# A change to a kernel

A Trainium2 kernel in raw Bass. Each change is traced through the code before it is run; then its result is given, and at the end why.

## The inputs

From the reference program:

~~~python
D_MODEL = 1024
BATCH = 1
SEQ = 256
DEPTH = 1
DEC_BATCH = 8
DEC_SEQ = 1
PAST_LEN = 256
PAGE_SIZE = 128
HEAD_DIM = 64
N_HEADS = D_MODEL // HEAD_DIM
ATTN_WIDTH = N_HEADS * HEAD_DIM
ROT_DIM = HEAD_DIM // 4
ROPE_THETA = 500000.0
MOBA_BLOCK = 256
MOBA_TOPK = 3
Q_CHUNK = 64
SSM_HEAD_DIM = 64
SSM_WIDTH = D_MODEL
SSM_HEADS = SSM_WIDTH // SSM_HEAD_DIM
SSM_GROUPS = 2
D_STATE = 128
CONV_W = 4
SSD_CHUNK = 128
CONV_DIM = SSM_WIDTH + 2 * SSM_GROUPS * D_STATE
MIX_WIDTH = ATTN_WIDTH + SSM_WIDTH
IN_COLS = 3 * ATTN_WIDTH + SSM_WIDTH + CONV_DIM + SSM_HEADS
PEER_HEADS = 8
PEER_NKEYS = 128
PEER_EXPERTS = PEER_NKEYS * PEER_NKEYS
PEER_QDIM = 256
PEER_TOPK = 16
PEER_CHUNK = 256
EPS = 1e-6
NEG_INF = -1e30
kernel_name = 'hybrid_moba_ssd_peer_step'
~~~

The reference program's inputs, by name, type and shape:

~~~text
x_prompt: float32 [1, 256, 1024]
x_sample: float32 [8, 1, 1024]
cache_k: float32 [1, 20, 128, 16, 64]
cache_v: float32 [1, 20, 128, 16, 64]
page_table: int32 [8, 2]
state_conv: float32 [1, 8, 3, 1536]
state_ssm: float32 [1, 8, 16, 64, 128]
g_mix: float32 [1, 1024]
w_in: float32 [1, 1024, 5648]
conv_w: float32 [1, 4, 1536]
conv_b: float32 [1, 1536]
dt_bias: float32 [1, 16]
a_log: float32 [1, 16]
d_skip: float32 [1, 16]
g_attn: float32 [1, 1024]
g_ssd: float32 [1, 1024]
w_out: float32 [1, 2048, 1024]
g_ffn: float32 [1, 1024]
peer_wq: float32 [1, 1024, 2048]
peer_keys: float32 [1, 8, 2, 128, 128]
peer_u: float32 [1, 16384, 1024]
peer_v: float32 [1, 16384, 1024]
g_final: float32 [1024]
~~~

## The kernel

This version passes the check below. Parts that the changes do not touch are left out, as marked.

~~~python
import math
from contextlib import ExitStack
import numpy as np
import concourse.bass as bass
from concourse import mybir
ALU = mybir.AluOpType
ACT = mybir.ActivationFunctionType
F32 = mybir.dt.float32
F32R = mybir.dt.float32r
BF16 = mybir.dt.bfloat16
U32 = mybir.dt.uint32
I32 = mybir.dt.int32
AX_X = mybir.AxisListType.X
P = 128
D = 1024
KD = D // P
TP = 256
NB = 8
NT = TP + NB
TT = TP // P
# ... lines 21 to 26 left out
ROT = HD // 4
# ... lines 28 to 33 left out
PROJ = 4 * KD + CONV_CH
MIXC = 2 * KD
PH = 8
NKEY = 128
TOPK = 16
RING = 4
HS, NS = 4, 6
N_IN, N_OUT, N_Q = PROJ, KD * MIXC // KD, 2 * PH
# ... lines 42 to 44 left out
GRP = 4
NG = NKEY // GRP
PIECE = 4 * P
RAW = 8
HL = 4
# ... lines 50 to 68 left out
def constants():
# ... lines 70 to 72 left out
    half = ROT // 2
# ... lines 74 to 95 left out
def build(nc, t):
    ctx = ExitStack()
    with ctx:
        def sb(name, shape, dt=F32, where=ctx):
            return where.enter_context(nc.sbuf_tensor(name, shape, dt))
        def ps(name, where, shape=(P, 512)):
            return where.enter_context(nc.psum_tensor(name, list(shape), F32))
        stage_sems = []
        def sem(name):
# ... lines 105 to 114 left out
        ring = sb("ring", [P, RING, KD, P])
        res = sb("res", [P, KD, NT])
        rffn = sb("rffn", [P, NT])
# ... lines 118 to 121 left out
        ring_full = [lasting(f"ring_full{s}") for s in range(RING)]
        ring_used = [lasting(f"ring_used{s}") for s in range(RING)]
        def chain(eng, name):
            s, n = sem(name), [0]
# ... lines 126 to 131 left out
        def chain_loop(eng, s, base):
            n = [0]
            def link(*ins):
                for x in ins:
                    x.then_inc(s, 1)
                n[0] += len(ins)
                eng.wait_ge(s, base + n[0])
            return link
# ... lines 140 to 150 stand in the diff
            cmx[:, at - C_LAST:at - C_LAST + n]
            for at, n in ((C_ROPC, NT), (C_ROPS, NT), (C_AM, 3 * P), (C_CM, P), (C_HM, NH), (C_SB, NB)))
        mix = sb("mix", [P, MIXC, NT], where=st)
        with ExitStack() as early:
# ... lines 155 to 163 left out
        xn = sb("xn", [P, KD, NT], where=st)
# ... lines 165 to 233 left out
        x_in = [sem(f"x_in{n}") for n in range(4)]
        (cst_in, par_in, wdt_in, cmx_in, sel_in, old_in, ptab_in) = map(sem, (
            "cst_in", "par_in", "wdt_in", "cmx_in", "sel_in", "old_in", "ptab_in"))
        squared, summed, var1, root1, normed, pj_copied = map(sem, ("squared", "summed", "var1", "root1", "normed", "pj_copied"))
        dt_ready, dt_a, dt_b, dt_c, dt_d, dec_in, dd_exp, te_in, te_out, acs_ready, tok_ready, tok_copied = map(sem, (
            "dt_ready", "dt_a", "dt_b", "dt_c", "dt_d", "dec_in", "dd_exp", "te_in", "te_out", "acs_ready", "tok_ready",
            "tok_copied"))
        conv_done, silu_done, convs_done, silus_done, cb_ready, cb_copied, dd_done, dds_done, xdt_done, bc_ready, bc_copied, bc_kept, bc_in = map(
            sem, ("conv_done", "silu_done", "convs_done", "silus_done", "cb_ready", "cb_copied", "dd_done", "dds_done",
                  "xdt_done", "bc_ready", "bc_copied", "bc_kept", "bc_in"))
        hs_full = [sem(f"hs_full{s}") for s in range(HS)]
        hs_out = [sem(f"hs_out{s}") for s in range(HS)]
        decayed, fed, st_done, ys_done = map(sem, ("decayed", "fed", "st_done", "ys_done"))
        acs_kept, bcx_in, x_turned, x_copied, xw_ready, d_ready, eb_ready, e_ready, w_ready, hb_ready, h0_copied, h1_done, y_ready, y_done = map(
            sem, ("acs_kept", "bcx_in", "x_turned", "x_copied", "xw_ready", "d_ready", "eb_ready", "e_ready", "w_ready", "hb_ready",
                  "h0_copied", "h1_done", "y_ready", "y_done"))
        sw_free, qk_ready, s_ready, maxed, expd, p_ready, p_turned, pt_copied, o_ready, o_copied = map(sem, (
            "sw_free", "qk_ready", "s_ready", "maxed", "expd", "p_ready", "p_turned", "pt_copied", "o_ready",
            "o_copied"))
        page_full = [sem(f"page_full{s}") for s in range(NS)]
        (page_used, picked, zeroed, q_spread, own_ready, own_copied, max6, exp6, p6_ready, sel6_in, pt6_ready, pts_ready,
         v6_ready, v6_masked, o6_ready, att_s) = map(sem, (
             "page_used", "picked", "zeroed", "q_spread", "own_ready", "own_copied", "max6", "exp6", "p6_ready", "sel6_in",
             "pt6_ready", "pts_ready", "v6_ready", "v6_masked", "o6_ready", "att_s"))
        sums_read, k_kept, o_hi, o_lo, o_used, mix_hi, mix_lo = map(sem, (
            "sums_read", "k_kept", "out_hi", "out_lo", "out_used", "mix_hi", "mix_lo"))
        raw_o = ring[:].rearrange("p s k n -> p (s k n)").rearrange("p (r n) -> p r n", r=RAW)
        (z_done, gated, sq_s, sum_s, var_s, root_s, mixed_s, sq_p, sum_p, var_p, root_p, mixed_p, sq_l, sum_l, var_l, root_l,
         mixed_l, res_done) = map(sem, (
# ... lines 263 to 267 left out
        with nc.Block() as block:
            @block.sync
            def _(sp):
                for n in range(4):
                    sp.dma_start(res[:, 2 * n:2 * n + 2], t["x"][:, 2 * n:2 * n + 2]).then_inc(x_in[n], 16)
                def tile(i):
                    s = i % RING
                    sp.wait_ge(ring_used[s], i // RING + 1)
                    sp.dma_start(ring[:, s], t["w_ring"][i].rearrange("p (a b) -> p a b", a=KD)).then_inc(ring_full[s], 16)
# ... lines 277 to 350 left out
                sp.wait_ge(pj_copied, N_IN)
# ... lines 352 to 354 left out
                for i in range(N_IN + RING, N_IN + N_OUT + RING):
                    sp.wait_ge(o_lo, 2 * (i - N_IN - RING) + 2)
                    sp.dma_start(ring[:, i % RING], t["w_ring"][i].rearrange("p (a b) -> p a b", a=KD)).then_inc(ring_full[i % RING], 16)
# ... lines 358 to 397 left out
            def _(pe):
# ... lines 399 to 409 left out
                def tile(i):
                    s = i % RING
                    pe.wait_ge(ring_full[s], 16 * (i // RING) + 16)
# ... lines 413 to 416 left out
                    mm.then_inc(ring_used[s], 1)
# ... lines 418 to 590 left out
                pe.wait_ge(pj_copied, N_IN)
# ... lines 592 to 610 left out
            def _(act):
# ... lines 612 to 621 left out
                def copy(i):
                    at = CT[i] if i < CONV_CH else (Q0, K0, V0, Z0)[(i - CONV_CH) % 4] + (i - CONV_CH) // 4
                    act.wait_ge(ring_used[i % RING], i // RING + 2)
                    nc.scalar.copy(proj[:, at, :], pj[i % 2][:, 0:NT]).then_inc(pj_copied, 1)
# ... lines 626 to 648 left out
                def probs_out(c):
                    for j in range(2):
                        act.wait_ge(p_turned, 2 * c + j + 1)
                        nc.scalar.copy(pt[:, j], hd[j][:, 0:3 * P]).then_inc(pt_copied, 1)
                def attended(c):
                    for j in range(2):
                        r = slice(j * HD, (j + 1) * HD)
                        act.wait_ge(o_ready, 2 * c + j + 1)
                        nc.scalar.copy(mix[r, c, 0:TP], hd[j][r, 0:TP]).then_inc(o_copied, 1)
# ... lines 658 to 678 left out
                for i in range(6, CONV_CH):
                    copy(i)
                    silu(i - 1)
                    if i == 7:
                        act.wait_ge(bc_ready, 1)
                        nc.scalar.copy(brow.rearrange("b a n -> b (a n)"), hd[0][0:NB]).then_inc(bc_copied, 1)
                silu(CONV_CH - 1)
                silu_samples(1)
                for c in range(KD):
# ... lines 688 to 696 left out
                    nc.scalar.copy(h0[:], xbp[:, TP:TP + P]).then_inc(h0_copied, 1)
# ... lines 698 to 709 left out
                act.wait_ge(pj_copied, N_IN)
# ... lines 711 to 719 left out
                act.wait_ge(ring_used[(N_IN - 1) % RING], (N_IN - 1) // RING + 2)
# ... lines 721 to 727 left out
                def out_high(first, end):
                    for n in range(first, end):
                        s = n // 2 % RING
                        act.wait_ge(ring_full[s], 16 * ((N_IN + n // 2) // RING) + 16)
                        if n >= HL:
                            act.wait_ge(o_used, n - HL + 1)
                        nc.scalar.copy(wo[:, n % HL, 0], raw_o[:, n % RAW]).then_inc(o_hi, 1)
                act.wait_ge(k_kept, 16)
                for n in range(2):
                    act.wait_ge(mixed_s, 4 * n + 4)
                    nc.scalar.copy(mixr[:, 0, KD + 4 * n:KD + 4 * n + 4], mix[:, KD + 4 * n:KD + 4 * n + 4]).then_inc(mix_hi, 1)
                act.wait_ge(pt6_ready, 1)
                out_high(0, HL)
                for n in range(2):
                    act.wait_ge(mixed_p, 4 * n + 4)
                    nc.scalar.copy(mixr[:, 0, 4 * n:4 * n + 4, 0:TP], mix[:, 4 * n:4 * n + 4, 0:TP]).then_inc(mix_hi, 1)
# ... lines 744 to 751 left out
                nc.scalar.copy(mixr[:, 0, 0:KD, TP:NT], mix[:, 0:KD, TP:NT]).then_inc(mix_hi, 1)
                out_high(12, 2 * N_OUT)
            @block.vector
            def _(dve):
                own = sem("c_own")
# ... lines 757 to 824 left out
                for k in range(TT):
                    last = acs[:, (k + 1) * P - 1:(k + 1) * P]
                    nc.vector.tensor_scalar(x[:, k * P:(k + 1) * P], acs[:, k * P:(k + 1) * P], last, -1.0,
                                            ALU.subtract, ALU.mult).then_inc(te_in, 1)
# ... lines 829 to 842 left out
                for k in range(TT):
                    at = k * GROUPS * P
                    nc.vector.tensor_tensor(cb[:, k], bcp[:, at:at + GROUPS * P].rearrange("p (g t) -> p g t", g=GROUPS),
                                            cmask.unsqueeze(1).broadcast_to([P, GROUPS, P]), ALU.mult).then_inc(cb_copied, 1)
# ... lines 847 to 1031 left out
                link(nc.vector.tensor_tensor(tmp6, mix[:, 0:KD, TP:NT], par[:, P_GAT:P_GAT + KD].unsqueeze(2).broadcast_to([P, KD, NB]),
                                             ALU.mult))
                dve.wait_ge(root_l, 1)
                nc.vector.tensor_tensor(mix[:, 0:KD, TP:NT], tmp6, rr[:, 0, TP:NT].unsqueeze(1).broadcast_to([P, KD, NB]), ALU.mult
                                        ).then_inc(mixed_l, 1)
                dve.wait_ge(mixed_l, 1)
                mix_low(4, slice(0, KD), slice(TP, NT))
# ... lines 1039 to 1042 left out
                dve.wait_ge(res_done, KD)
        st.close()
        recycle()
        N_U = NPIECE // 2
# ... lines 1047 to 1053 stand in the diff
            bv = sb("bv", [P, 2, TG, BW], where=s8)
            bkey = sb("bkey", [P, BR, BW // BR + 2], where=s8)
            gtmp = sb("gtmp", [P, 2, TP], where=s8)
            warm = sb("warm", [P, 1], where=s8)
            xst = sb("xst", [NB, D], where=s8)
            eidx = sb("eidx", [P, NB], I32, where=s8)
            hdot = sb("hdot", [P, 2, NB], where=s8)
            wz = sb("wz", [P, NB, NB], where=s8)
            ss = sb("ss", [P, TILES, 2], where=s8)
            rs10 = sb("rs10", [P, TILES], where=s8)
            head = acts[:].rearrange("p r n -> p (r n)")
# ... lines 1065 to 1068 left out
            tail = acts[:, R0:NKEY].rearrange("p r n -> p (r n)")
            spot = [0]
            def view(*shape):
                n = math.prod(shape)
                at = spot[0]
                spot[0] += n
                assert spot[0] <= LATE * TP
                names = "abcde"[:len(shape)]
                flat = tail[:, at:at + n]
                if len(shape) == 1:
                    return flat
                return flat.rearrange(f"p ({' '.join(names)}) -> p {' '.join(names)}", **dict(zip(names[1:], shape[1:])))
            xn = view(KD, NT)
            keys = view(2 * PH, NKEY)
            qst = view(RING, NT)
            scp = view(2 * PH, TT, NKEY)
            scs = view(2 * PH, NKEY)
            scs2 = view(2, NKEY)
            rest = view(TT, 2, NKEY)
            cand = view(TT, 2, TOPK * TOPK)
            sv = view(TT, 2, TOPK)
            siu = view(TT, 2, PH + 1, TOPK).bitcast(U32)
            bests = view(TT, PH + 1, TOPK)
            bis = view(TT, PH + 1, TOPK).bitcast(U32)
            ab = view(2, TT, PH + 1, TOPK).bitcast(U32)
            abf = view(2, TT, PH + 1, TOPK)
# ... lines 1095 to 1101 stand in the diff
            raw = ring[:].rearrange("p (a s) k n -> p (a s k n)", a=1).rearrange("p (r n) -> p r n", r=RAW)
            bank = [ps(f"bank{i}", s8) for i in range(8)]
            qb, scb, tb = bank[4:8], bank[2:4], bank[4:6]
            s8b, stb = bank[0], bank[1]
            ub, rb, acc, smp = bank[0:2], bank[2:4], bank[4:8], bank[0:2]
            akey = bank[7][:, 0:P]
            sib = [part(bank[6], 0, 2, PH + 1, TOPK), part(bank[7], P, 2, PH + 1, TOPK)]
            scaled, sq8_done, sum8, var8, root8, sumt, srep_done, roott = map(sem, (
                "scaled", "sq8_done", "sum8", "var8", "root8", "sumt", "srep_done", "roott"))
            (keys_in, cleared, xn_done, x_split, sm_moved, found_done, exp8, sub8, g_done, back, turned8,
             ig_done, key_laid) = map(sem, (
                 "keys_in", "cleared", "xn_done", "x_split", "sm_moved", "found_done", "exp8", "sub8",
                 "g_done", "back", "turned8", "ig_done", "key_laid"))
            (xst_ready, xst_done, eidx_done, dot_done, gelu_s, wz_zero, wz_done, smp_done, gfin_in, acc_done, sq10, var10, root10,
# ... lines 1116 to 1121 stand in the diff
            raw_full = [sem(f"raw_full{i}") for i in range(RAW)]
            (hi_done, lo_done, used, gelu_done, g_b, g_mm, g_out, g_kept, row_done, wg_hi, wg_done) = map(sem, (
                "hi_done", "lo_done", "piece_used", "gelu_done", "g_b", "g_mm", "g_out", "g_kept", "row_done", "wg_hi", "wg_done"))
            rows_in = [sem(f"rows_in{b}") for b in range(NB)]
            x_in8 = [sem(f"x_in8{b}") for b in range(2)]
            LO_P = [r for r in range(RAW) if r not in LO_V]
            base, freed = (N_IN + N_OUT) // RING, N_IN // RING
            order = [("q", 0), ("q", 1), ("s", 0), ("q", 2), ("s", 1), ("q", 3), ("s", 2), ("s", 3)]
            with nc.Block() as block:
# ... lines 1131 to 1143 stand in the diff
                    for h in range(PH):
                        sp.dma_start(scs2[h * NB:(h + 1) * NB], scs[0:NB, 2 * h:2 * h + 2]).then_inc(sm_moved, 16)
                    def stream(first, end):
                        with sp.Fori(first, end) as i:
                            for r in range(RAW):
                                sp.wait_ge(lo_done, i * RAW + (r - RAW + 1))
                                sp.dma_start(raw[:, r], t["uv"][i * RAW + r]).then_inc(raw_full[r], 16)
# ... lines 1151 to 1153 left out
                    for h in range(PH):
                        sp.dma_start(fsm[:, :, h], found[h * NB:(h + 1) * NB, :, 0, PH]).then_inc(back, 16)
                    stream(R0 // 4 - 1, N_U // RAW)
                    def v_piece(g, r):
                        return t["v_rows"][bass.ds(g * GRP + r // 2, 1)].rearrange("a p n -> p (a n)")[:, r % 2 * (D // 2):(r % 2 + 1) * (D // 2)]
                    for r in range(RAW):
                        sp.wait_ge(lo_done, N_U - RAW + r + 1)
                        sp.dma_start(raw[:, r], v_piece(0, r)).then_inc(raw_full[r], 16)
                    def v_stream(first, end):
                        with sp.Fori(first, end) as i:
                            for r in range(RAW):
# ... lines 1165 to 1168 left out
                                sp.dma_start(raw[:, r], v_piece(i, r)).then_inc(raw_full[r], 16)
# ... lines 1170 to 1173 left out
                    for b in range(NB):
                        if b == 0:
                            sp.wait_ge(wg_done, GRP * GS)
                            sp.wait_ge(wg_hi, GRP * GS)
# ... lines 1178 to 1180 left out
                        sp.dma_start(xb[:, b % 2], t["x_rows"][b:b + 1].broadcast_to([P, D])).then_inc(x_in8[b % 2], 16)
# ... lines 1182 to 1186 left out
                    for n in range(2 * TT + 2):
                        k, half = (TT, n) if n < 2 else ((n - 2) // 2, n % 2)
                        rows = NB if k == TT else P
                        sp.wait_ge(y_done, n + 1)
                        store(sp, t["y_out"][k * P:k * P + rows, half * (D // 2):(half + 1) * (D // 2)],
                              y10[0:rows, k, half * (D // 2):(half + 1) * (D // 2)])
                    sp.wait_ge(out_done, 16 * outs[0])
                @block.gpsimd
                def _(pool):
                    def low(piece, r):
                        pool.wait_ge(hi_done, piece + 1)
                        nc.gpsimd.tensor_tensor(hl[:, r % HL, 1], raw[:, r], hl[:, r % HL, 0].bitcast(F32),
                                                ALU.subtract).then_inc(lo_done, 1)
                    def v_lows(first, end):
                        with pool.Fori(first, end) as i:
                            for r in LO_P:
                                low(i * RAW + (N_U + r), r)
# ... lines 1204 to 1209 stand in the diff
                    v_lows(0, GS)
                    pool.wait_ge(wg_done, GRP * GS)
                    pool.wait_ge(wg_hi, GRP * GS)
                    pool.wait_ge(eidx_done, 1)
                    for g in range(GS, GS + NB // 2):
                        for r in LO_P:
                            low(g * RAW + (N_U + r), r)
# ... lines 1217 to 1219 left out
                    for g in range(GV, GV + NB // 2):
                        for r in LO_P:
                            low(g * RAW + (N_U + r), r)
# ... lines 1223 to 1228 left out
                def _(pe):
                    opened(pe, *sc_ready)
                    def square_sums():
                        pe.wait_ge(sq8_done, KD)
                        for k in range(KD):
# ... lines 1234 to 1240 stand in the diff
                                                ).then_inc(xst_ready, 1)
                    def scales_by_token():
                        pe.wait_ge(root8, 1)
                        pe.wait_ge(srep_done, 1)
                        for n in range(TT + 1):
# ... lines 1246 to 1261 stand in the diff
                                pe.wait_ge(q_copied[s], i + 2)
                                pe.wait_ge(sc_copied[b], i * 4 + (2 * (s // 2) + 1))
                                for k in range(TILES):
                                    n = min(P, NT - k * P)
                                    mm = nc.tensor.matmul(scb[b][0:n, k * P:(k + 1) * P], qst[:, s, k * P:k * P + n],
                                                          keys[:, i * RING + s, :], start=True, stop=True)
                                mm.then_inc(sc_ready[b], 1)
                            if i == 0 and (kind, s) == ("q", 1):
                                square_sums()
                            if i == 2 and (kind, s) == ("q", 1):
                                scales_by_token()
                            if i == 3 and (kind, s) == ("q", 1):
                                turn_samples()
                    def up(turn, j, wait=True):
# ... lines 1276 to 1278 left out
                        for a in range(2):
                            r = 2 * j + a
                            pe.wait_ge(hi_done, turn * RAW + (r + 1))
                            for n, (m, x) in enumerate(((0, 0), (0, 1), (1, 0))):
                                if m == 1:
# ... lines 1284 to 1290 stand in the diff
                        if m >= 2:
                            pe.wait_ge(g_kept, m - 1)
                        pe.wait_ge(g_b, m + 1)
# ... lines 1294 to 1297 left out
                    def down(g, p, last=False):
                        for s in range(GRP):
                            pe.wait_ge(wg_done, g * GRP + (s + 1))
                            for half in range(2):
                                r = 2 * s + half
                                if last and s == GRP - 1:
                                    break
                                pe.wait_ge(hi_done, g * RAW + (N_U + r + 1))
# ... lines 1306 to 1315 left out
                    def last_chunk(p):
# ... lines 1317 to 1320 left out
                        for k in range(TT):
                            for half in range(2):
                                for a, m in ((0, 0), (1, 0), (0, 1)):
                                    mm = nc.tensor.matmul(acc[2 * k + half][:], split[:, p, 2 * s + a, k * P:(k + 1) * P],
                                                          hl[:, (2 * s + half) % HL, m], start=False, stop=(m == 1))
# ... lines 1326 to 1330 left out
                    def samples():
# ... lines 1332 to 1334 left out
                        for b in range(NB):
                            pe.wait_ge(rows_in[b], 32)
                            for half in range(2):
# ... lines 1338 to 1344 stand in the diff
                        up(0, j, wait=j > 1)
                    with pe.Fori(1, R0 // 4) as i:
                        for j in range(4):
# ... lines 1348 to 1350 left out
                    pe.wait_ge(back, 16 * PH)
                    for n in range(3):
                        if n == 2:
                            pe.wait_ge(ig_done, 1)
                        for k in range(TT):
                            nc.tensor.transpose(tb[n % 2][:, k * P:(k + 1) * P],
                                                found[:, n, k, 0:PH].rearrange("p h k -> p (h k)"), ident)
# ... lines 1358 to 1367 left out
                    with pe.Fori(0, GX // 2) as i:
# ... lines 1369 to 1375 left out
                def _(act):
                    opened(act, *q_copied, *sc_copied)
                    def high(piece):
                        r = piece % RAW
                        act.wait_ge(raw_full[r], 16 * (piece // RAW) + 16)
                        if piece >= HL:
                            act.wait_ge(used, piece - HL + 1)
# ... lines 1383 to 1398 stand in the diff
                                        nc.scalar.copy(xst[:, half * (D // 2):(half + 1) * (D // 2)], smp[half][0:NB]).then_inc(xst_done, 1)
# ... lines 1400 to 1406 stand in the diff
                                               ).then_inc(sc_copied[b], 1)
                                nc.scalar.copy(scs[0:NB, i * RING + s, :], scb[b][0:NB, TP:TP + P]).then_inc(sc_copied[b], 1)
                                if i == N_Q // RING - 1 and s >= 2:
                                    high(2 * s - 4)
                                    high(2 * s - 3)
                    nc.scalar.copy(akey, iota).then_inc(key_laid, 1)
                    def gelu(row):
# ... lines 1414 to 1419 left out
                        if cut < TP:
                            ins = nc.scalar.activation(acts[:, row, cut:TP], src[:, cut:TP], ACT.Gelu)
# ... lines 1422 to 1424 left out
                    def keep(m):
                        act.wait_ge(g_out, m + 1)
                        nc.scalar.copy(acts[:, R0 + m + 1:NKEY, m * TG:(m + 1) * TG].rearrange("p c t -> p t c"),
                                       rb[m % 2][:].rearrange("p (t c) -> p t c", t=TG)[:, :, R0 + m + 1:NKEY]).then_inc(g_kept, 1)
                    for row in range(NKEY):
                        high(2 * row + HL)
# ... lines 1431 to 1433 left out
                        high(2 * row + HL + 1)
                        if row == R0 - 16:
                            act.wait_ge(sub8, TT + 1)
                            nc.scalar.activation(found[:, 2], found[:, 2], ACT.Exp).then_inc(exp8, 1)
                    def weighted_high(g, n):
                        if g == 0:
                            act.wait_ge(used, N_U)
                            act.wait_ge(g_out, NTG)
# ... lines 1442 to 1448 stand in the diff
                        for n in range(RAW):
                            piece = N_U + HL + g * RAW + n
                            if piece < NPIECE:
                                high(piece)
                            if n < GRP and g < NG - 1:
                                weighted_high(g + 1, n)
                        if g == GX + 1:
                            act.wait_ge(smp_done, 1)
                            for half in range(2):
                                nc.scalar.activation(sqd[0:NB, half * (D // 2):(half + 1) * (D // 2)], smp[half][0:NB], ACT.Square,
                                                     accum_out=ss[0:NB, TT, half:half + 1]).then_inc(sq10, 1)
# ... lines 1460 to 1475 left out
                def _(dve):
                    for k in range(KD):
                        nc.vector.tensor_scalar(xn[:, k], res[:, k], par[:, P_GFFN + k:P_GFFN + k + 1], None, ALU.mult
                                                ).then_inc(scaled, 1)
                    nc.vector.memset(siu[:, :, :, PH], 0).then_inc(cleared, 1)
                    nc.vector.memset(bests[:, :, PH], 0.0).then_inc(cleared, 1)
                    nc.vector.memset(bis[:, :, PH], 0).then_inc(cleared, 1)
# ... lines 1483 to 1487 left out
                    nc.vector.tensor_copy(tick[:, 1:2], tick[:, 0:1]).then_inc(x_split, 1)
                    link = chain(dve, "c_top")
                    dve.wait_ge(sum8, 1)
                    link(nc.vector.tensor_scalar(rffn[:], s8b[:, 0:NT], 1.0 / D, EPS, ALU.mult, ALU.add))
# ... lines 1492 to 1505 stand in the diff
                        link(*[nc.vector.max_index(idx[:, 0:8], val[:, 0:8], src) for src, spare, val, idx in lanes])
                        link(*[nc.vector.match_replace(spare, val[:, 0:8], src, -3e38) for src, spare, val, idx in lanes])
                        link(*[nc.vector.max(val[:, 8:16], spare) for src, spare, val, idx in lanes])
                        link(*[nc.vector.max_index(idx[:, 8:16], val[:, 8:16], spare) for src, spare, val, idx in lanes])
                    def choose(n, h, tiles, src):
                        top16([(src(k, side), rest[0:n, k, side], sv[0:n, k, side], siu[0:n, k, side, h])
                               for k in tiles for side in range(2)])
                        link(*[nc.vector.tensor_tensor(
                            cand[0:n, k, 0].rearrange("p (a b) -> p a b", a=TOPK),
                            sv[0:n, k, 0].unsqueeze(2).broadcast_to([n, TOPK, TOPK]),
                            sv[0:n, k, 1].unsqueeze(1).broadcast_to([n, TOPK, TOPK]), ALU.add) for k in tiles])
                        top16([(cand[0:n, k, 0], cand[0:n, k, 1], bests[0:n, k, h], bis[0:n, k, h]) for k in tiles])
                    for h in range(PH):
# ... lines 1519 to 1521 left out
                    hb = PH * NB
                    dve.wait_ge(sm_moved, 16 * PH)
                    choose(hb, PH, range(1), lambda k, side: scs2[0:hb, side])
                    w = found[:, 2]
# ... lines 1526 to 1533 stand in the diff
                         nc.vector.tensor_single_scalar(ab[:, 1], bis, 15, ALU.bitwise_and))
                    link(nc.vector.tensor_copy(abf, ab))
                    eq = scp.rearrange("p a t n -> p (a t n)")
                    e = eq[:, 0:(PH + 1) * TOPK * TOPK].rearrange("p (x a) -> p x a", a=TOPK)
                    e4 = eq[:, 0:(PH + 1) * TOPK * TOPK].rearrange("p (h k a) -> p h k a", h=PH + 1, k=TOPK)
                    for side in range(2):
                        for k in range(TT):
                            link(nc.vector.tensor_tensor(
                                e, abf[:, side, k].rearrange("p h k -> p (h k)").unsqueeze(2).broadcast_to([P, (PH + 1) * TOPK, TOPK]),
                                akey[:, 0:TOPK].unsqueeze(1).broadcast_to([P, (PH + 1) * TOPK, TOPK]), ALU.is_equal))
                            link(nc.vector.tensor_tensor(e4, e4, sib[k][:, side].unsqueeze(2).broadcast_to([P, PH + 1, TOPK, TOPK]),
# ... lines 1545 to 1579 left out
                    def finish(row):
# ... lines 1581 to 1583 left out
                        nc.vector.tensor_tensor(acts[:, row, 0:cut], acts[:, row, 0:cut], gtmp[:, row % 2, 0:cut],
# ... lines 1585 to 1590 left out
                        if s > 0:
                            finish(R0 + s)
                        if s + 2 < NTG:
                            one_hots(s + 2)
# ... lines 1595 to 1601 stand in the diff
                        dve.wait_ge(hi_done, g * RAW + (N_U + r + 1))
                        nc.vector.tensor_tensor(hl[:, r % HL, 1], raw[:, r], hl[:, r % HL, 0].bitcast(F32), ALU.subtract).then_inc(lo_dve, 1)
                    def dot(b):
                        dve.wait_ge(rows_in[b], 16)
# ... lines 1606 to 1614 left out
                    def scale(k, rows, n, out):
                        dve.wait_ge(gfin_in, 16)
                        dve.wait_ge(root10, n)
                        for half in range(2):
# ... lines 1619 to 1675 left out
        "w_ring": np.concatenate([w_mix, w_out, tiles(x["peer_wq"][0]).reshape(N_Q, P, D)]),
# ... lines 1677 to 1716 left out
~~~

## The check

Each version is built for the chip and then run in the instruction-level simulator with its race detector on. The run must end, and the outputs must be finite and agree with the reference within bounds. A version can fail by a data race, a semaphore race, a deadlock, NaN or inf, wrong values, a read of memory that it has not written, or a refusal by the build. The simulator fills memory that was never written with NaN and refuses most reads of bytes that still belong to an earlier tile.

## Change 1, to the kernel above

~~~diff
--- before.py
+++ after.py
@@ -140,11 +140,6 @@
         def opened(eng, *sems):
             for s in sems:
                 eng.sem_inc(s, 1)
-        def load_ring(sp, i):
-            for s in range(RING):
-                sp.wait_ge(ring_used[s], i + 1)
-                sp.dma_start(ring[:, s], t["w_ring"][i * RING + s].rearrange("p (a b) -> p a b", a=KD)
-                             ).then_inc(ring_full[s], 16)
         st = ctx.enter_context(ExitStack())
         cmx = sb("cmx", [P, C_ALL - C_LAST], where=st)
         rope_c, rope_s, amask, cmask, head_of, row_of = (
@@ -1047,7 +1042,7 @@
         MT = TT * P
         LATE = NKEY - R0
         with ExitStack() as s8:
-            split = sb("split", [P, 2, KD, TP], F32R, where=s8)
+            split = sb("split", [P, 2, KD, NT], F32R, where=s8)
             acts = sb("acts", [P, NKEY, TP], where=s8)
             hl = sb("hl", [P, HL, 2, PIECE], F32R, where=s8)
             av = sb("av", [P, 2, TG, P], where=s8)
@@ -1095,7 +1090,7 @@
             rs = view(TT, PH + 1)
             tick = view(2)
             rtok = view(TT + 1)
-            srep = view(PH * NB)
+            srep = view(2 * NB)
             sq8, xs = part(head, 0, KD, NT), part(head, KD * NT, KD, NT)
             found = view(3, TT, PH + 1, TOPK)
             fsm = keys[0:NB, 0:3].rearrange("p n (h k) -> p n h k", h=PH)
@@ -1116,6 +1111,7 @@
              y_done, lo_dve, x_kept) = map(sem, (
                  "xst_ready", "xst_done", "eidx_done", "dot_done", "gelu_s", "wz_zero", "wz_done", "smp_done",
                  "gfin_in", "acc_done", "sq10", "var10", "root10", "y10_done", "lo_dve", "x_kept"))
+            q_hi, q_lo, q_used, x_hi = map(sem, ("q_hi", "q_lo", "q_used", "x_hi"))
             q_copied = [sem(f"q_copied{i}") for i in range(RING)]
             sc_ready = [sem(f"sc_ready{i}") for i in range(2)]
             sc_copied = [sem(f"sc_copied{i}") for i in range(2)]
@@ -1131,13 +1127,15 @@
                 @block.sync
                 def _(sp):
                     sp.dma_start(keys, t["keys"]).then_inc(keys_in, 16)
-                    with sp.Fori(1, N_Q // RING) as i:
-                        for s in range(RING):
-                            sp.wait_ge(ring_used[s], i + (freed + 1))
-                            sp.dma_start(ring[:, s], t["w_ring"][i * RING + (N_IN + N_OUT + s)].rearrange("p (a b) -> p a b", a=KD)
-                                         ).then_inc(ring_full[s], 16)
+                    for i in range(RING, N_Q):
+                        s = i % RING
+                        if i < 2 * RING:
+                            sp.wait_ge(ring_used[s], freed + 2)
+                        else:
+                            sp.wait_ge(q_lo, 2 * (i - 2 * RING) + 2)
+                        sp.dma_start(ring[:, s], t["w_ring"][N_IN + N_OUT + i].rearrange("p (a b) -> p a b", a=KD)).then_inc(ring_full[s], 16)
                     for r in range(RAW):
-                        sp.wait_ge(ring_used[r // 2], freed + N_Q // RING + 1)
+                        sp.wait_ge(q_lo, 2 * (N_Q - 2 * RING) + r + 1)
                         sp.dma_start(raw[:, r], t["uv"][r]).then_inc(raw_full[r], 16)
                     for b in range(2):
                         sp.wait_ge(sc_copied[b], 4 * N_Q // RING + 1)
@@ -1204,6 +1202,10 @@
                     def gather(b, rows):
                         nc.gpsimd.indirect_dma_start(rows8[:, b], None, rows, bass.IndirectOffsetOnAxis(ap=eidx[:, b:b + 1], axis=0)
                                                      ).then_inc(rows_in[b], 16)
+                    for n in range(2 * (N_Q - RING)):
+                        pool.wait_ge(q_hi, n + 1)
+                        nc.gpsimd.tensor_tensor(hl[:, n % HL, 1], raw[:, n % RAW], hl[:, n % HL, 0].bitcast(F32), ALU.subtract
+                                                ).then_inc(q_lo, 1)
                     with pool.Fori(0, N_U // RAW) as i:
                         for r in range(RAW):
                             low(i * RAW + r, r)
@@ -1234,7 +1236,7 @@
                             mm = nc.tensor.matmul(s8b[:, 0:NT], ones, sq8[:, k], start=(k == 0), stop=(k == KD - 1))
                         mm.then_inc(sum8, 1)
                     def turn_samples():
-                        pe.wait_ge(xn_done, 1)
+                        pe.wait_ge(xn_done, 2)
                         pe.wait_ge(roott, 2)
                         for k in range(KD):
                             nc.tensor.transpose(smp[k // 4][0:NB, k % 4 * P:(k % 4 + 1) * P], xs[:, k, TP:NT], ident
@@ -1246,16 +1248,31 @@
                             of = rffn[0:1, n * P:(n + 1) * P] if n < TT else srep[0:1]
                             mm = nc.tensor.matmul(stb[0:of.shape[1], n:n + 1], of, ones[0:1, 0:1], start=True, stop=True)
                         mm.then_inc(sumt, 1)
+                    def scaled_tile(t, s):
+                        pe.wait_ge(x_split, 3)
+                        for a in range(2):
+                            n = 2 * (t - RING) + a
+                            pe.wait_ge(q_hi, n + 1)
+                            for kind, (m, x) in enumerate(((0, 0), (0, 1), (1, 0))):
+                                if m == 1:
+                                    pe.wait_ge(q_lo, n + 1)
+                                for k in range(4):
+                                    mm = nc.tensor.matmul(qb[s][:, 0:NT], hl[:, n % HL, m, k * P:(k + 1) * P], split[:, x, 4 * a + k],
+                                                          start=(a + kind + k == 0), stop=(a + kind + k == 6))
+                            mm.then_inc(q_used, 1)
                     for i in range(N_Q // RING):
                         for kind, s in order:
-                            if kind == "q":
-                                pe.wait_ge(ring_full[s], 16 * i + 16 * (base + 1))
-                                pe.wait_ge(q_copied[s], i + 1)
+                            if kind == "q" and i == 0:
+                                pe.wait_ge(ring_full[s], 16 * (base + 1))
+                                pe.wait_ge(q_copied[s], 1)
                                 for k in range(KD):
-                                    if i == 0 and s == 0:
+                                    if s == 0:
                                         pe.wait_ge(scaled, k + 1)
                                     mm = nc.tensor.matmul(qb[s][:, 0:NT], ring[:, s, k], xn[:, k], start=(k == 0), stop=(k == KD - 1))
                                 mm.then_inc(ring_used[s], 1)
+                            elif kind == "q":
+                                pe.wait_ge(q_copied[s], i + 1)
+                                scaled_tile(i * RING + s, s)
                             else:
                                 b = s % 2
                                 pe.wait_ge(keys_in, 16)
@@ -1284,7 +1301,7 @@
                                     pe.wait_ge(lo_done, turn * RAW + (r + 1))
                                 for k in range(4):
                                     kk = 4 * a + k
-                                    mm = nc.tensor.matmul(out, hl[:, r % HL, m, k * P:(k + 1) * P], split[:, x, kk],
+                                    mm = nc.tensor.matmul(out, hl[:, r % HL, m, k * P:(k + 1) * P], split[:, x, kk, 0:TP],
                                                           start=(kk == 0 and n == 0), stop=(kk == KD - 1 and n == 2))
                             mm.then_inc(used, 1)
                     def route(m):
@@ -1338,7 +1355,6 @@
                                 mm = nc.tensor.matmul(smp[half][0:NB], wz[:, b], rows8[:, b, half * (D // 2):(half + 1) * (D // 2)],
                                                       start=False, stop=(b == NB - 1))
                         mm.then_inc(smp_done, 1)
-                    pe.wait_ge(x_split, 3)
                     pe.wait_ge(roott, 2)
                     pe.wait_ge(xst_done, 2)
                     for j in range(4):
@@ -1383,16 +1399,37 @@
                         nc.scalar.copy(hl[:, r % HL, 0], raw[:, r]).then_inc(hi_done, 1)
                     for k in range(KD):
                         nc.scalar.activation(sq8[:, k], res[:, k], ACT.Square).then_inc(sq8_done, 1)
+                    def q_high(n):
+                        t = RING + n // 2
+                        act.wait_ge(ring_full[t % RING], 16 * (base + t // RING) + 16)
+                        if n >= HL:
+                            act.wait_ge(q_used, n - HL + 1)
+                        nc.scalar.copy(hl[:, n % HL, 0], raw[:, n % RAW]).then_inc(q_hi, 1)
                     for i in range(N_Q // RING):
                         for kind, s in order:
                             b = s % 2
                             if kind == "q":
-                                act.wait_ge(ring_used[s], i + (freed + 2))
+                                n = 2 * (RING * (i - 1) + s)
+                                ahead = i > 0 and n + HL < 2 * (N_Q - RING)
+                                if ahead:
+                                    q_high(n + HL)
+                                if i == 0:
+                                    act.wait_ge(ring_used[s], freed + 2)
+                                else:
+                                    act.wait_ge(q_used, n + 2)
                                 act.wait_ge(sc_ready[b], i * 2 + 1)
                                 nc.scalar.copy(qst[:, s], qb[s][:, 0:NT]).then_inc(q_copied[s], 1)
+                                if ahead:
+                                    q_high(n + HL + 1)
                                 if i == 0 and s == 2:
                                     act.wait_ge(var8, 1)
                                     nc.scalar.activation(rffn[:], rffn[:], ACT.Sqrt).then_inc(root8, 1)
+                                    for half in range(2):
+                                        k = slice(half * KD // 2, (half + 1) * KD // 2)
+                                        act.wait_ge(xn_done, half + 1)
+                                        nc.scalar.copy(split[:, 0, k], xs[:, k]).then_inc(x_hi, 1)
+                                    for piece in range(HL):
+                                        q_high(piece)
                                 if i == N_Q // RING - 1 and s == 2:
                                     for half in range(2):
                                         act.wait_ge(xst_ready, 4 * half + 4)
@@ -1400,7 +1437,7 @@
                                 if i == 2 and s == 2:
                                     act.wait_ge(sumt, 1)
                                     nc.scalar.copy(rtok[:, 0:TT], stb[:, 0:TT]).then_inc(roott, 1)
-                                    nc.scalar.copy(rtok[0:PH * NB, TT:TT + 1], stb[0:PH * NB, TT:TT + 1]).then_inc(roott, 1)
+                                    nc.scalar.copy(rtok[0:2 * NB, TT:TT + 1], stb[0:2 * NB, TT:TT + 1]).then_inc(roott, 1)
                             else:
                                 act.wait_ge(sc_ready[b], i * 2 + (s // 2 + 2))
                                 nc.scalar.copy(scp[:, i * RING + s].rearrange("p t n -> p (t n)"), scb[b][:, 0:TP]
@@ -1442,7 +1479,7 @@
                             act.wait_ge(row_done, LATE - 1)
                         else:
                             act.wait_ge(used, g * RAW + (N_U - RAW))
-                        nc.scalar.copy(split[:, g % 2, 2 * n], acts[:, g * GRP + n, :]).then_inc(wg_hi, 1)
+                        nc.scalar.copy(split[:, g % 2, 2 * n, 0:TP], acts[:, g * GRP + n, :]).then_inc(wg_hi, 1)
                     for n in range(GRP):
                         weighted_high(0, n)
                     for g in range(NG):
@@ -1492,14 +1529,19 @@
                     nc.vector.reciprocal(rffn[:], rffn[:]).then_inc(var8, 1)
                     def split_x():
                         dve.wait_ge(root8, 1)
-                        nc.vector.tensor_copy(srep[0:1].rearrange("p (h b) -> p h b", h=PH), rffn[0:1, TP:NT].unsqueeze(1).broadcast_to([1, PH, NB])
+                        nc.vector.tensor_copy(srep[0:1].rearrange("p (h b) -> p h b", h=2), rffn[0:1, TP:NT].unsqueeze(1).broadcast_to([1, 2, NB])
                                               ).then_inc(srep_done, 1)
                         dve.wait_ge(scaled, KD)
-                        nc.vector.tensor_tensor(xs, xn, rffn[:].unsqueeze(1).broadcast_to([P, KD, NT]), ALU.mult).then_inc(xn_done, 1)
-                        dve.wait_ge(xn_done, 1)
-                        nc.vector.tensor_copy(split[:, 0], xs[:, :, 0:TP]).then_inc(x_split, 1)
-                        dve.wait_ge(x_split, 2)
-                        nc.vector.tensor_tensor(split[:, 1], xs[:, :, 0:TP], split[:, 0].bitcast(F32), ALU.subtract).then_inc(x_split, 1)
+                        for half in range(2):
+                            k = slice(half * KD // 2, (half + 1) * KD // 2)
+                            nc.vector.tensor_tensor(xs[:, k], xn[:, k], rffn[:].unsqueeze(1).broadcast_to([P, KD // 2, NT]), ALU.mult
+                                                    ).then_inc(xn_done, 1)
+                        for half in range(2):
+                            k = slice(half * KD // 2, (half + 1) * KD // 2)
+                            dve.wait_ge(xn_done, half + 1)
+                            dve.wait_ge(x_hi, half + 1)
+                            nc.vector.tensor_tensor(split[:, 1, k], xs[:, k], split[:, 0, k].bitcast(F32), ALU.subtract
+                                                    ).then_inc(x_split, 1)
                     split_x()
                     def top16(lanes):
                         link(*[nc.vector.max(val[:, 0:8], src) for src, spare, val, idx in lanes])
@@ -1526,8 +1568,8 @@
                     link(nc.vector.tensor_tensor(w, bests, bests[:, :, :, 0:1].broadcast_to([P, TT, PH + 1, TOPK]), ALU.subtract))
                     dve.wait_ge(roott, 2)
                     for k in range(TT):
-                        nc.vector.tensor_scalar(w[:, k, 0:PH], w[:, k, 0:PH], rtok[:, k:k + 1], None, ALU.mult).then_inc(sub8, 1)
-                    nc.vector.tensor_scalar(w[0:hb, 0, PH], w[0:hb, 0, PH], rtok[0:hb, TT:TT + 1], None, ALU.mult).then_inc(sub8, 1)
+                        nc.vector.tensor_scalar(w[:, k, 0:2], w[:, k, 0:2], rtok[:, k:k + 1], None, ALU.mult).then_inc(sub8, 1)
+                    nc.vector.tensor_scalar(w[0:2 * NB, 0, PH], w[0:2 * NB, 0, PH], rtok[0:2 * NB, TT:TT + 1], None, ALU.mult).then_inc(sub8, 1)
                     dve.wait_ge(key_laid, 1)
                     link(*[nc.vector.tensor_copy(sib[k], siu[:, k]) for k in range(TT)],
                          nc.vector.tensor_single_scalar(ab[:, 0], bis, 4, ALU.logical_shift_right),
@@ -1595,7 +1637,7 @@
                     def parts(g, p):
                         for s in range(GRP):
                             dve.wait_ge(wg_hi, g * GRP + (s + 1))
-                            nc.vector.tensor_tensor(split[:, p, 2 * s + 1], acts[:, g * GRP + s, :], split[:, p, 2 * s].bitcast(F32),
+                            nc.vector.tensor_tensor(split[:, p, 2 * s + 1, 0:TP], acts[:, g * GRP + s, :], split[:, p, 2 * s, 0:TP].bitcast(F32),
                                                     ALU.subtract).then_inc(wg_done, 1)
                     def low(g, n):
                         r = LO_V[n]
~~~

### Trace

1. The hunks in order.
- H1 drops `load_ring`.
- H2 widens `split` to `[P, 2, KD, NT]`.
- H3 shrinks `srep` to `2 * NB`.
- H4 adds `q_hi, q_lo, q_used, x_hi`.
- H5: SP loads q tiles 4..15 into `ring`, gated on `ring_used` or `q_lo`; the first `uv` loads are gated on `q_lo`.
- H6: Pool writes `hl[:, n % HL, 1]` for n = 0..23 and increments `q_lo`.
- H7: `turn_samples` waits for `xn_done` 2.
- H8: `scaled_tile`, matmuls from `hl` and `split` into `qb[s]` (banks 4..7), with `start`/`stop` flags and `q_used`.
- H9, H13, H16: slices `0:TP` of `split`.
- H10 removes PE's `x_split` wait before `up`.
- H11: ACT gains `q_high`, new waits for the `qst` copy, and the writes of `split[:, 0]` (`x_hi`).
- H12: the `rtok` copy covers 16 rows.
- H14: DVE `split_x` in halves.
- H15: `rtok` scales heads 0..1 only.

2. Constants. N_Q = 16, RING = 4, HL = 4, RAW = 8. A ring slot holds KD·P = 1024 values, a `raw` piece 512, so slot s is `raw` 2s and 2s+1. Piece n belongs to tile 4 + n//2. Its slot (n//2) % 4 matches `raw[:, n % 8]`.

3. H5, loads. Tiles 0..3 come from the earlier loop `range(N_IN + RING, N_IN + N_OUT + RING)`. Tiles 4..7 wait for `ring_used[s] >= freed + 2`, which PE's i = 0 matmul gives, as in the old loop at i = 1. Tile 8 overwrites slot 0 (pieces 0, 1) after `q_lo >= 2`. Tile 15 overwrites slot 3 (pieces 14, 15) after 2·7+2 = 16. Pool's low n follows `q_hi >= n + 1`, so ACT's read is finished too. The `uv` load r waits for 2·8 + r + 1, which is piece 16 + r, the last user of `raw[:, r]`; the top value 24 is reached. `q_high` waits for `16 * (base + t // RING) + 16`: for t = 4 that is 16·(base+2), the second q load of the slot. Each slot has one DMA in flight, so the count is unambiguous.

4. Reuse of `hl`. `q_high(n)` overwrites `hl[:, n % 4, 0]` after `q_used >= n - 3`, so PE has finished piece n−4. PE passed `q_lo >= n - 3` before that increment, so Pool's read of the high part is finished as well. The increment sits on the last matmul, and the Trainium skill, TensorE: Matmul & The Clock Gate, states that matmuls end in program order. Pool's write to the low slot follows `q_hi`, and through it PE's reads. Pieces 0..3 are first writes in this block.

5. Later users of `hl`. ACT's `high(0), high(1)` run at i = 3, step ("s", 2), and `high(2), high(3)` at ("s", 3). Both come after step ("q", 3), where n = 2·(8+3) = 22 and ACT waits for `q_used >= 24`. All q pieces are consumed by then. Pool's `low` loop follows `hi_done`.

6. Can the waits form a cycle? At i = 0, s = 2, ACT waits for `var8`, then `xn_done`. DVE produces `xn_done` after `root8` and `scaled`, needing nothing further from ACT; it waits for `x_hi` only after both increments. `q_high(0..3)` need tiles 4 and 5, gated by PE's ("q", 0) and ("q", 1), which are already done. PE's ("s", 1) waits for `q_copied[1]`, given earlier. At i = 1, s = 0: `q_high(4)` needs `q_used >= 1`. PE needs `x_split >= 3`, `q_hi >= 1`, `q_lo >= 1` and `q_copied[0] >= 2`, all available. At i = 1, s = 2: n = 4, `q_high(8)` needs tile 8, hence `q_lo >= 2`, and `q_used >= 5`; PE reaches piece 4 after ("s", 0), whose `q_copied[0] >= 3` ACT gave at s = 0. `ahead` covers n + 4 and n + 5 for n = 0..18, so pieces 4..23 are all issued and `q_hi` reaches 24. `x_split` counts tick plus two halves, 3. No cycle appears.

7. The `qst` copy. For i ≥ 1 ACT waits for `q_used >= n + 2`, both halves of the tile. PE's `q_copied[s] >= i + 1` guards bank reuse, with one opening increment and one copy per round. The `sc_ready` wait is unchanged.

8. The `split` buffer. ACT writes `split[:, 0, k]` over all NT columns after `xn_done`; DVE writes `split[:, 1, k]` after `x_hi`. PE reads both after `x_split >= 3`. This wait is taken in `scaled_tile` before any `up`, which closes H10. `xs` lives in `head`, whose next writer (`gelu`) comes on ACT well after. Growth is 2·8·8·4 = 512 bytes; the total cannot be formed from the printed lines. ACT writing F32R into SBUF matches the operand kind of `high`. N = 264 fp32 columns fits a 512-column bank.

9. The flags in `scaled_tile`. Here a ∈ {0,1}, kind ∈ {0,1,2}, k ∈ {0..3}. `a + kind + k == 0` holds only at (0,0,0), the first of 24 matmuls. `== 6` requires the maximum 1+2+3, only the last. Does the sum cover the product? Tile layout `p (a b)` with a = KD puts chunks 4a..4a+3 in piece half a, paired with `split[:, x, 4 * a + k]`. The terms hi·hi, hi·lo and lo·hi form the full split product. The Trainium skill, PSUM — Partial Sum Buffer, states that the first flag clears the bank's bits; banks 4..7 hold one group each at that time.

10. Scaling. Tiles 0..3 (heads 0, 1, two tiles a head) use unscaled `xn` and need `rtok`. Tiles 4..15 (heads 2..7) use `xs = xn·rffn`, already scaled. So `w[:, k, 0:2]` is the right set. For samples, `scs2[h * NB:(h + 1) * NB]` puts heads 0, 1 in rows 0..15, matching `2 * NB` in `srep`, in the `stb` matmul (`of.shape[1]` = 16), in the `rtok` copy and in the final scale. No row 16..63 of `rtok[:, TT]` is read in the printed lines. Top-k order is unchanged by a positive scale. `sub8` still counts TT + 1, though its increments now sit on ops covering only part of `w`. ACT's Exp reads all of `found[:, 2]`; the full write was completed by `link` before those ops, which orders it.

11. Small hunks. `turn_samples` reads `xs[:, k, TP:NT]` for all k, so `xn_done` 2 is needed and given. The `0:TP` slices keep shapes equal to `acts[:, row, :]`; `last_chunk` indexes `k * P:(k + 1) * P` within TP. The body of `down` is left out. `load_ring` has no printed caller. `ring_used` ends lower than before; no printed wait needs the old value. The parameter `t` in `scaled_tile` and the local in `q_high` shadow only inside those functions. Four more semaphores are added; the total is not countable here.

12. Weighing. No race, cycle, unwritten read or wrong term follows from the printed lines. The riskiest new access is ACT's overwrite of `hl[:, n % HL, 0]`, closed by `act.wait_ge(q_used, n - HL + 1)`, and next SP's reload of a ring slot, closed by `q_lo >= 2 * (i - 2 * RING) + 2`. The remaining risk lies in space, semaphore count and unseen uses of `split`. The version is expected to pass.

Verdict before the run: it passes the check (chance of passing: 80 in 100).

### Result

The version passed the check. It also gave the right result on a Trainium2 chip.

## Why change 1 passed

A near version failed with a semaphore race:

~~~text
SemaphoreRace: DVE (I-11279) waits for semaphore $120 x_split >= 3, which can be met by DVE (I-11276) (incremented it to 3) and also by Activation (I-8748) (incremented it to 4): on hardware the wait may pass after either.
~~~

From that version to this one:

~~~diff
--- before.py
+++ after.py
@@ -1112,5 +1112,5 @@
                  "xst_ready", "xst_done", "eidx_done", "dot_done", "gelu_s", "wz_zero", "wz_done", "smp_done",
                  "gfin_in", "acc_done", "sq10", "var10", "root10", "y10_done", "lo_dve", "x_kept"))
-            q_hi, q_lo, q_used = map(sem, ("q_hi", "q_lo", "q_used"))
+            q_hi, q_lo, q_used, x_hi = map(sem, ("q_hi", "q_lo", "q_used", "x_hi"))
             q_copied = [sem(f"q_copied{i}") for i in range(RING)]
             sc_ready = [sem(f"sc_ready{i}") for i in range(2)]
@@ -1250,5 +1250,5 @@
                         mm.then_inc(sumt, 1)
                     def scaled_tile(t, s):
-                        pe.wait_ge(x_split, 5)
+                        pe.wait_ge(x_split, 3)
                         for a in range(2):
                             n = 2 * (t - RING) + a
@@ -1428,5 +1428,5 @@
                                         k = slice(half * KD // 2, (half + 1) * KD // 2)
                                         act.wait_ge(xn_done, half + 1)
-                                        nc.scalar.copy(split[:, 0, k], xs[:, k]).then_inc(x_split, 1)
+                                        nc.scalar.copy(split[:, 0, k], xs[:, k]).then_inc(x_hi, 1)
                                     for piece in range(HL):
                                         q_high(piece)
@@ -1540,5 +1540,5 @@
                             k = slice(half * KD // 2, (half + 1) * KD // 2)
                             dve.wait_ge(xn_done, half + 1)
-                            dve.wait_ge(x_split, half + 2)
+                            dve.wait_ge(x_hi, half + 1)
                             nc.vector.tensor_tensor(split[:, 1, k], xs[:, k], split[:, 0, k].bitcast(F32), ALU.subtract
                                                     ).then_inc(x_split, 1)
~~~

The most fragile place was the hand-off of `split` from ACT to DVE to PE. ACT writes `split[:, 0, k]` in two halves. DVE reads each half and writes `split[:, 1, k]`. The rule behind the message is this: an increment that a wait does not count must be ordered after the wait or after the increments that the wait counts.

In the near version ACT's copies and DVE's subtracts both incremented `x_split`, and DVE waited with `dve.wait_ge(x_split, half + 2)`. The tick gave 1 and ACT's first copy gave 2. At half = 1 the threshold 3 was meant for ACT's second copy, but DVE's own first subtract also brings the count to 3. The message matches this: I-11279 waits for 3, I-11276 (likely that subtract) raised it to 3, and I-8748 (likely ACT's second copy) raised it to 4. On a chip the second subtract could then read `split[:, 0, 4:8]` before ACT had written it (not run).

This version separates the producers. ACT increments `x_hi`, and `dve.wait_ge(x_hi, half + 1)` counts only ACT's copies. In the printed lines `x_split` is incremented by DVE alone: the tick plus two subtracts. So `pe.wait_ge(x_split, 3)` is the final count. It covers both low halves and, through `x_hi`, both high halves.

The trace in hindsight. The forecast was right. Step 8 decided it by following `xn_done`, `x_hi` and `x_split >= 3`. It never asked whether each semaphore has a single incrementing engine, and step 12 ranked `hl` as riskier.

One phrase of step 9 is false as written: the terms hi·hi, hi·lo and lo·hi are not "the full split product", since `((0, 0), (0, 1), (1, 0))` leaves out lo·lo. `up` uses the same three terms, and the run stayed within bounds.

Steps 3, 8, 10 and 11 rested partly on left-out lines: the earlier `ring_used` counts, the per-head waits, the SBUF total, the body of `down` and the semaphore count. The passing build and run settle space, semaphore count and the unseen uses of `split`.

To carry over. When a change moves one stage of a producer chain to another engine, list every engine that increments each semaphore waited on. Check that each increment a wait does not count is ordered after that wait or after the increments that it counts.
